# A change to a kernel

A Trainium2 kernel in raw Bass. Each change is traced through the code before it is run; then its result is given, and at the end why.

## The inputs

From the reference program:

~~~python
D_MODEL = 1024
BATCH = 1
SEQ = 512
DEPTH = 2
EPS = 1e-6
MLSTM_HEADS = 4
MLSTM_HEAD_DIM = 128
MLSTM_WIDTH = MLSTM_HEADS * MLSTM_HEAD_DIM
MLSTM_CHUNK = 128
CONV_GROUPS = 4
CONV_CH = D_MODEL // 2
CONV_K = 3
IN0_WIDTH = 4 * MLSTM_WIDTH + 2 * MLSTM_HEADS + 3 * CONV_CH
MIX0_WIDTH = MLSTM_WIDTH + CONV_CH
SB_HEADS = 16
SB_HEAD_DIM = D_MODEL // SB_HEADS
SB_BLOCK = 128
PEER_HEADS = 8
PEER_NKEYS = 128
PEER_EXPERTS = PEER_NKEYS * PEER_NKEYS
PEER_QDIM = 256
PEER_HALF = PEER_QDIM // 2
PEER_TOPK = 16
PEER_TOKEN_BLOCK = 128
kernel_name = "hybrid_mlstm_conv_stickbreak_peer"
_drawn_inputs = setup_inputs
def setup_inputs(seed: int = 0) -> dict:
    key = jax.random.key(seed)
    ks = iter(jax.random.split(key, 40))
    nrm = lambda shape, s: jax.random.normal(next(ks), shape, jnp.float32) * s
    gain = lambda n: 1.0 + 0.02 * jax.random.normal(next(ks), (n,), jnp.float32)
    D = D_MODEL
    inp = {}
    inp["x"] = nrm((BATCH, SEQ, D), 1.0)
    inp["c"] = nrm((BATCH, D), 1.0)
    inp["l0_ada_w"] = nrm((D, 6 * D), 0.2 * D ** -0.5)
    inp["l0_ada_b"] = nrm((6 * D,), 0.01)
    inp["l0_norm_mix"] = gain(D)
    inp["l0_w_in"] = nrm((D, IN0_WIDTH), D ** -0.5)
    inp["l0_b_igate"] = nrm((MLSTM_HEADS,), 0.5)
    inp["l0_b_fgate"] = jnp.linspace(3.0, 6.0, MLSTM_HEADS, dtype=jnp.float32) + nrm((MLSTM_HEADS,), 0.1)
    inp["l0_conv_w"] = nrm((CONV_K, CONV_CH), CONV_K ** -0.5)
    inp["l0_mlstm_norm"] = gain(MLSTM_WIDTH)
    inp["l0_w_out"] = nrm((MIX0_WIDTH, D), MIX0_WIDTH ** -0.5)
    inp["l0_norm_ffn"] = gain(D)
    inp["l0_peer_wq"] = nrm((D, PEER_HEADS * PEER_QDIM), D ** -0.5)
    inp["l0_peer_k1"] = nrm((PEER_NKEYS, PEER_HALF), PEER_HALF ** -0.5)
    inp["l0_peer_k2"] = nrm((PEER_NKEYS, PEER_HALF), PEER_HALF ** -0.5)
    inp["l0_peer_u"] = nrm((PEER_EXPERTS, D), D ** -0.5)
    inp["l0_peer_v"] = nrm((PEER_EXPERTS, D), PEER_HEADS ** -0.5)
    inp["l1_ada_w"] = nrm((D, 6 * D), 0.2 * D ** -0.5)
    inp["l1_ada_b"] = nrm((6 * D,), 0.01)
    inp["l1_norm_mix"] = gain(D)
    inp["l1_w_qkv"] = nrm((D, 3 * D), D ** -0.5)
    inp["l1_q_norm"] = gain(SB_HEAD_DIM)
    inp["l1_k_norm"] = gain(SB_HEAD_DIM)
    inp["l1_w_out"] = nrm((D, D), D ** -0.5)
    inp["l1_norm_ffn"] = gain(D)
    inp["l1_peer_wq"] = nrm((D, PEER_HEADS * PEER_QDIM), D ** -0.5)
    inp["l1_peer_k1"] = nrm((PEER_NKEYS, PEER_HALF), PEER_HALF ** -0.5)
    inp["l1_peer_k2"] = nrm((PEER_NKEYS, PEER_HALF), PEER_HALF ** -0.5)
    inp["l1_peer_u"] = nrm((PEER_EXPERTS, D), D ** -0.5)
    inp["l1_peer_v"] = nrm((PEER_EXPERTS, D), PEER_HEADS ** -0.5)
    return inp
def setup_inputs(seed=0):
    import zlib
    import numpy as np
    out = dict(_drawn_inputs(seed))
    spreads = {}
    factors = {'l0_b_igate': 43.312,
     'l0_mlstm_norm': 2.868,
     'l1_ada_b': 2.75,
     'l1_norm_mix': 3.281,
     'l1_q_norm': 6.577,
     'l1_k_norm': 6.454,
     'l1_norm_ffn': 10.156}
    for name, (base, spread) in spreads.items():
        noise = np.random.default_rng([zlib.crc32(name.encode()), seed]).standard_normal(out[name].shape)
        drawn = base * np.exp(spread * noise) if base else spread * noise
        out[name] = __import__('jax').numpy.asarray(drawn.astype(out[name].dtype))
    for name, factor in factors.items():
        out[name] = (out[name] * factor).astype(out[name].dtype)
    return out
~~~

## The kernel

This version passes the check below. Parts that the changes do not touch are left out, as marked.

~~~python
from contextlib import ExitStack
import concourse.bass as bass
from concourse import mybir
F32 = mybir.dt.float32
F32R = mybir.dt.float32r
BF16 = mybir.dt.bfloat16
U32 = mybir.dt.uint32
ALU = mybir.AluOpType
ACT = mybir.ActivationFunctionType
AX_X = mybir.AxisListType.X
ds = bass.ds
P = 128
SEQ = 512
D = 1024
DC = D // P
EPS = 1e-6
CH = SEQ // P
HEADS = 4
SB_HEADS = 16
HD = D // SB_HEADS
PH = 8
TOPK = 16
NKEYS = 128
GROUP = 8
NGROUP = NKEYS // GROUP
V_TURNS = (NGROUP - 4) // 2
UNIT = 2
U_EARLY, U_GATES = 40, 64
QUAD = 4
LOW_AHEAD = 2
BATCH = 64
NBATCH = SEQ // BATCH
LOWEST = -3.0e38
MASKED = -1.0e30
HEADS_FROM = 13
ADA_FROM = 11
NO_SIGN = 0x7FFFFFFF
N_IN = 29
N_OUT = DC
N_WQ = 2 * PH
N_DENSE = 2 * NKEYS
N_QKV = 3 * DC
IN0 = 0
OUT0 = IN0 + N_IN
# ... lines 45 to 50 left out
N_TILES = DENSE1 + N_DENSE
WQ = (WQ0, WQ1)
DENSE = (DENSE0, DENSE1)
OUTP = (OUT0, OUT1)
RING = 4
LEAD = 3
ADA = 6 * DC
def evacuators():
    dense = "a" * NKEYS + "d" * NKEYS
    layer = "d" * N_OUT + "a" * N_WQ + dense
    return "a" * N_IN + layer + "a" * N_QKV + layer
COUNTS = {"scores": N_WQ, "sc": N_WQ, "ranked": N_WQ, "gate_arg": 1, "gate_exp": 1, "ex": 3, "ex_tp": 3,
# ... lines 63 to 65 left out
NORMS = ("n0", "f0", "n1", "f1")
NORM_COUNTS = {"sq": DC, "acc": DC, "sum": 1, "var": 1, "std": 1, "diag": 2, "rstd": 1, "y": DC, "hi": DC, "lo": DC}
SHIFT = {"n0": (0, 0), "f0": (0, 3 * DC), "n1": (1, 0), "f1": (1, 3 * DC)}
def counted(layer):
    return {name: n * layer for name, n in COUNTS.items()}
def normed(tag, name):
    return NORMS.index(tag) * NORM_COUNTS[name]
EVAC = evacuators()
assert len(EVAC) == N_TILES
def emptied(kind, t):
    return EVAC[:t + 1].count(kind)
def build(nc, stream, x_t, c, ada, ada_b, gains, gate_b, conv_w, mnorm, keys, qk_norm, out_t):
# ... lines 78 to 81 left out
    def sb(name, shape, dt=F32):
        size = mybir.dt.size(dt)
        for n in shape[1:]:
            size *= n
        t = nc.alloc_sbuf_tensor_at(name, shape, dt, offset=place[0])
        place[0] += -(-size // 64) * 64
        assert place[0] <= limit, (name, place[0], limit)
        return t
# ... lines 90 to 101 left out
    mod = sb("mod", [P, 2, ADA])
    adab = sb("adab", [P, 2, ADA])
    gain = sb("gain", [P, 4, DC])
    scol = sb("scol", [P, 4, DC])
    g1p = sb("g1p", [P, 4, DC])
    gateb = sb("gateb", [HEADS, 2])
    convw = sb("convw", [P, HEADS, 3])
    mnormc = sb("mnormc", [P, HEADS])
    qkn = sb("qkn", [P, 2])
    keysT = sb("keysT", [P, 2, 2, NKEYS])
    cvec = sb("cvec", [P, D])
# ... lines 113 to 117 left out
    w_hi = sb("w_hi", [P, RING, D], F32R)
    w_lo = sb("w_lo", [P, RING, D], F32R)
    xT = sb("xT", [P, DC, SEQ])
    h_hi = sb("h_hi", [P, DC, SEQ], F32R)
    h_lo = sb("h_lo", [P, DC, SEQ], F32R)
    arena = place[0]
    KB = 1024
    ada_first = sb("ada_first", [P, 2 * DC, D])
    place[0] = arena + 64 * KB
    sq = sb("sq", [P, 2, SEQ])
    acc = sb("acc", [P, SEQ])
    hw = sb("hw", [P, DC, SEQ])
    place[0] = arena + 64 * KB
    diag = sb("diag", [P, 2, CH, P], F32R)
    assert place[0] <= limit
    place[0] = arena
    qT = sb("qT", [P, HEADS, SEQ])
    kT = sb("kT", [P, HEADS, SEQ])
    vT = sb("vT", [P, HEADS, SEQ])
    oT = sb("oT", [P, HEADS, SEQ])
# ... lines 138 to 140 left out
    chT = sb("chT", [P, HEADS, SEQ])
# ... lines 142 to 211 left out
    g_dram = [nc.dram_tensor(f"g_dram{l}", (NBATCH, P, NKEYS, BATCH), F32, kind="Internal").ap()
              for l in range(2)]
    gel_dram = [nc.dram_tensor(f"gel_dram{l}", (NKEYS, P, SEQ), F32, kind="Internal").ap() for l in range(2)]
    bank = [ctx.enter_context(nc.psum_tensor(f"bank{i}", [P, SEQ], F32)) for i in range(RING)]
    misc = [ctx.enter_context(nc.psum_tensor(f"misc{i}", [P, SEQ], F32)) for i in range(4)]
    sems = {}
    def S(name):
        if name not in sems:
            sems[name] = ctx.enter_context(nc.semaphore(name))
        return sems[name]
    landed = [S(f"landed{i}") for i in range(RING)]
    split_hi, split_lo, tile_done = S("split_hi"), S("split_lo"), S("tile_done")
    emptied_sem = {"a": S("emptied_a"), "d": S("emptied_d")}
    def wait(eng, sem, value):
        if isinstance(value, int) and value <= 0:
            return
        eng.wait_ge(sem, value)
    def zq(h, j, n):
        b = (bank, misc)[h % 2][min(j, 2)]
        return b[:, 0:P] if j == 3 else b[:, n * P:]
    def obank(h):
        return (bank, misc)[h % 2][3]
# ... lines 234 to 237 left out
        def load(i, s):
            sp_.dma_start(raw[:, s, :], stream[ds(i * RING + s, 1), :, :].rearrange("a p n -> p (a n)")
                          ).then_inc(landed[s], 16)
# ... lines 241 to 253 left out
        def link(ins, n=[0]):
            n[0] += 1
            ins.then_inc(S("pool_link"), 1)
            pool.wait_ge(S("pool_link"), n[0])
# ... lines 258 to 277 left out
        def low(t, off=0):
            s = t % RING
            pool.wait_ge(split_hi, t + 1 + off)
            pool.tensor_tensor(w_lo[:, s, :], raw[:, s, :], w_hi[:, s, :].bitcast(F32),
                               ALU.subtract).then_inc(split_lo, 1)
        def lows(first, end):
            wait(pool, split_lo, first)
            rounds = (end - first) // RING
            with pool.Fori(0, rounds) as i:
                for t in range(first, first + RING):
                    low(t, i * RING)
            for t in range(first + rounds * RING, end):
                low(t)
# ... lines 291 to 294 left out
    def _(act):
        def high(t, off=0):
            if t >= N_TILES:
                return
            s = t % RING
            act.wait_ge(landed[s], 16 * (t // RING + 1) + off * (16 // RING))
            wait(act, tile_done, t - RING + 1 + off)
            act.activation(w_hi[:, s, :], raw[:, s, :], ACT.Copy).then_inc(split_hi, 1)
        def link(ins, n=[0]):
            n[0] += 1
            ins.then_inc(S("act_link"), 1)
            act.wait_ge(S("act_link"), n[0])
        def square(tag, k, x_ready):
            act.wait_ge(*x_ready)
            wait(act, S("norm_acc"), normed(tag, "acc") + k - 1)
            act.activation(sq[:, k % 2, :], xT[:, k, :], ACT.Square).then_inc(S("norm_sq"), 1)
        small_in = [(xT[:], x_t), (cvec[:], c.partition_broadcast(P)), (adab[:], ada_b), (gain[:], gains),
                    (gateb[:], gate_b), (convw[:], conv_w), (mnormc[:], mnorm), (keysT[:], keys),
                    (qkn[:], qk_norm)]
        act.dma_start(small_in[0][0], small_in[0][1]).then_inc(S("x_landed"), 16)
        act.dma_start(small_in[1][0], small_in[1][1]).then_inc(S("c_landed"), 16)
        for n in range(4):
            act.dma_start(ada_first[:, 4 * n:4 * n + 4, :],
                          ada[4 * n:4 * n + 4, :, :].rearrange("a p n -> p a n")
                          ).then_inc(S(f"ada_first{n}"), 16)
        for dst, src in small_in[2:]:
            act.dma_start(dst, src).then_inc(S("small_landed"), 16)
        def ada_load(n, off=0):
            wait(act, S("ada_used"), n - 1 + off)
            src = ada[ds(2 * DC + n + off, 1), :, :].rearrange("a p n -> p (a n)")
            act.dma_start(ada_w[:, n % 2, :], src).then_inc(S(f"ada{n % 2}"), 16)
        act.wait_ge(S("const_ready"), 1)
        act.activation(ones_r[:], ones[:], ACT.Copy).then_inc(S("ones_r"), 1)
        act.wait_ge(S("c_landed"), 16)
        act.activation(cvec[:], cvec[:], ACT.Silu).then_inc(S("silu"), 1)
        for k in range(DC):
            square("n0", k, (S("x_landed"), 16))
        for t in range(LEAD):
            high(t)
        ada_load(0)
        ada_load(1)
        def norm(tag):
            l, part = SHIFT[tag]
            act.wait_ge(S("norm_var"), normed(tag, "var") + 1)
            act.activation(root_mean[:], root_mean[:], ACT.Sqrt).then_inc(S("norm_std"), 1)
            for k in range(DC):
                act.wait_ge(S("norm_y"), normed(tag, "y") + k + 1)
                act.activation(h_hi[:, k, :], hw[:, k, :], ACT.Identity, bias=mod[:, l, part + k:part + k + 1]
                               ).then_inc(S("norm_hi"), 1)
        norm("n0")
        def row_log():
            act.wait_ge(S("row_abs"), 1)
            act.preload_act_table_set("natural_log_exp_and_others")
            link(act.activation(t1[:], t1[:], ACT.Exp, scale=-1.0))
            act.activation(t1[:], t1[:], ACT.Ln, bias=1.0).then_inc(S("row_ln"), 1)
        def row_exps():
            act.wait_ge(S("row_m"), 1)
            for k in range(CH):
                mp = small[:, 0, k:k + 1]
                act.activation(iwrow[:, k, :], mrow[:, k, :], ACT.Exp, scale=-1.0, bias=mp)
                act.activation(small[:, 3, k:k + 1], small[:, 1, k:k + 1], ACT.Exp, scale=-1.0, bias=mp)
            act.activation(emrow[:], emrow[:], ACT.Exp, scale=-1.0).then_inc(S("row_exp"), 1)
            act.wait_ge(S("r_tp"), 1)
            for k in range(CH):
                last = act.activation(wrow[:, k, :], rrow[:, k, :], ACT.Exp, bias=small[:, 2, k:k + 1])
            last.then_inc(S("row_w"), 1)
        def head_work(h, step):
            if step == 0:
                act.wait_ge(S("v_tp"), h + 1)
                act.activation(v_nat[:, :, 0:P], misc[3][:].rearrange("p (c n) -> p c n", c=CH),
                               ACT.Copy).then_inc(S("v_nat"), 1)
                act.wait_ge(S("d_arg"), h + 1)
                act.activation(pt[:], pt[:], ACT.Exp, scale=-1.0).then_inc(S("d_exp"), 1)
            elif step == 2:
                act.wait_ge(S("den"), h + 1)
                act.activation(den_w[:, h, :], misc[1][:], ACT.Abs).then_inc(S("den_abs"), 1)
                act.wait_ge(S("hm"), h + 1)
                act.activation(qw[:, h, :], qT[:, h, :], ACT.Square).then_inc(S("hm_sq"), 1)
            elif step == 3:
                act.wait_ge(S("hm_var"), h + 1)
                act.activation(den_w[:, h, :], den_w[:, h, :], ACT.Sqrt).then_inc(S("hm_std"), 1)
        for m in range(N_IN):
            t = IN0 + m
            high(t + LEAD)
            if ADA_FROM <= m < ADA_FROM + 15:
                ada_load(2 * (m - ADA_FROM) + 2)
                ada_load(2 * (m - ADA_FROM) + 3)
            act.wait_ge(tile_done, t + 1)
            b = bank[t % RING]
            e = emptied_sem["a"]
# ... lines 385 to 389 left out
            elif which == 0:
                act.activation(qT[:, k, :], b[:], ACT.Copy, scale=float(P) ** -0.5).then_inc(e, 1)
            elif which == 6:
                act.activation(oT[:, k, :], b[:], ACT.Sigmoid).then_inc(e, 1)
            else:
                act.activation((kT, vT, cbT, ccT, chT)[which - 1][:, k, :], b[:], ACT.Copy).then_inc(e, 1)
            if m == 1:
                row_log()
            if m == 8:
                row_exps()
            if m >= HEADS_FROM:
                head_work(*divmod(m - HEADS_FROM, 4))
        for k in range(HEADS):
            act.wait_ge(S("conv"), k + 1)
            act.activation(h_hi[:, HEADS + k, :], chT[:, k, :], ACT.Copy).then_inc(S("conv_hi"), 1)
        for h in range(HEADS):
            act.wait_ge(S("mix"), h + 1)
            act.activation(h_hi[:, h, :], qT[:, h, :], ACT.Copy).then_inc(S("mix_hi"), 1)
        def projected_out(layer):
            for m in range(N_OUT):
                t = OUTP[layer] + m
                high(t + LEAD)
                square(f"f{layer}", m, (emptied_sem["d"], emptied("d", t)))
        def peer(layer):
            past = counted(layer)
            norm(f"f{layer}")
            def scores_out(m):
                act.wait_ge(S("scores"), past["scores"] + m + 1)
                act.activation(sc[:, m, :, :], misc[m % 2][:].rearrange("p (c n) -> p c n", c=CH),
                               ACT.Copy).then_inc(S("sc"), 1)
            for m in range(N_WQ):
                t = WQ[layer] + m
                high(t + LEAD)
                act.wait_ge(tile_done, t + 1)
                wait(act, S("scores"), past["scores"] + m - 1)
                act.activation(qs[:, m % 2, :], bank[t % RING][:], ACT.Copy
                               ).then_inc(emptied_sem["a"], 1)
                if m:
                    scores_out(m - 1)
# ... lines 429 to 431 left out
            def u_tile(n, off=0):
                t, s = t0 + n, n % 4
                high(t + LEAD, off)
                act.wait_ge(tile_done, t + 1 + off)
                wait(act, stored[s], past["gel_stored"] + 16 * (n // 4) + off * 4)
                act.activation(gel[:, s, :], bank[t % RING][:], ACT.Gelu).then_inc(emptied_sem["a"], 1)
                act.wait_ge(emptied_sem["a"], emptied("a", t) + off)
                act.dma_start(gel_dram[layer][ds(n + off, 1)].rearrange("a p t -> p (a t)"), gel[:, s, :]
                              ).then_inc(stored[s], 16)
# ... lines 441 to 519 left out
        def root(m):
            act.wait_ge(S("qk_var"), m + 1)
            act.activation(qrs[:], qrs[:], ACT.Sqrt).then_inc(S("qk_std"), 1)
        def v_out(k):
            act.wait_ge(S("av_tp"), k + 1)
            act.activation(av[:, :, k * P:(k + 1) * P], misc[k % 2][:].rearrange("p (c n) -> p c n", c=CH),
                           ACT.Copy).then_inc(S("av_out"), 1)
# ... lines 527 to 556 left out
        def stick_highs(h):
            wait(act, S("logw"), CH * h)
            for j in range(CH):
                act.wait_ge(S("sp"), CH * h + j + 1)
                act.activation(sp_hi[:, j, j * P:], sp[:, h % 2, j, j * P:], ACT.Copy
                               ).then_inc(S("sp_hi"), 1)
        def weights(h):
            for j in range(CH):
                act.wait_ge(S("logw"), CH * h + together[j])
                wait(act, S("att_out"), h)
                act.activation(att[:, j, j * P:], zq(h, j, j), ACT.Exp).then_inc(S("att"), 1)
        def mixed(h):
            o = HD * (h % 2)
            act.wait_ge(S("att_out"), h + 1)
            act.activation(h_hi[o:o + HD, h // 2, :], obank(h)[o:o + HD, :], ACT.Copy
                           ).then_inc(S("o_hi"), 1)
# ... lines 573 to 585 left out
        for m in range(DC):
            act.wait_ge(emptied_sem["d"], emptied("d", N_TILES - 1) - DC + m + 1)
            act.dma_start(out_t[:, m, :], xT[:, m, :]).then_inc(S("out_stored"), 16)
    @block.tensor
    def _(pe):
        def tile(t, hi, lo, off=0, ready=None):
            b = bank[t % RING]
            pe.wait_ge(split_lo, t + 1 + off)
            if t >= RING:
                k = EVAC[t - RING]
                pe.wait_ge(emptied_sem[k], emptied(k, t - RING) + off)
            for k in range(DC):
                if ready:
# ... lines 599 to 603 left out
                mm = pe.matmul(b[:], wl, hi(k), start=False, stop=(k == DC - 1))
            mm.then_inc(tile_done, 1)
        def h_tile(t, **kw):
            tile(t, lambda k: h_hi[:, k, :], lambda k: h_lo[:, k, :], **kw)
        def norm(tag):
            pe.wait_ge(S("norm_acc"), normed(tag, "acc") + DC)
            for k in range(CH):
                last = pe.matmul(misc[0][:, k:k + 1], acc[:, k * P:(k + 1) * P], mean[:], start=True, stop=True)
            last.then_inc(S("norm_sum"), 1)
            for n in range(2):
                pe.wait_ge(S("norm_diag"), normed(tag, "diag") + n + 1)
                last = pe.matmul(misc[1][:], ones_r[:], diag[:, n].rearrange("p c t -> p (c t)"), start=(n == 0),
                                 stop=(n == 1))
            last.then_inc(S("norm_rstd"), 1)
        def first_tiles(tag, t0):
            for t in (t0, t0 + 1):
                pe.wait_ge(split_lo, t + 1)
                if t >= RING:
                    pe.wait_ge(emptied_sem[EVAC[t - RING]], emptied(EVAC[t - RING], t - RING))
                for k in range(DC):
                    if t == t0:
                        pe.wait_ge(S("norm_hi"), normed(tag, "hi") + k + 1)
                    w = slice(k * P, (k + 1) * P)
                    pe.matmul(bank[t % RING][:], w_hi[:, t % RING, w], h_hi[:, k, :], start=(k == 0), stop=False)
                    pe.matmul(bank[t % RING][:], w_lo[:, t % RING, w], h_hi[:, k, :], start=False, stop=False)
            for t in (t0, t0 + 1):
                for k in range(DC):
                    if t == t0:
                        pe.wait_ge(S("norm_lo"), normed(tag, "lo") + k + 1)
                    mm = pe.matmul(bank[t % RING][:], w_hi[:, t % RING, k * P:(k + 1) * P], h_lo[:, k, :],
                                   start=False, stop=(k == DC - 1))
                mm.then_inc(tile_done, 1)
        pe.wait_ge(S("const_ready"), 1)
        pe.wait_ge(S("ones_r"), 1)
        norm("n0")
        def head_work(h, step):
            if step == 0:
                wait(pe, S("hm_var"), h)
                for k in range(CH - 1):
                    last = pe.transpose(misc[2][:, k * P:(k + 1) * P], kT[:, h, k * P:(k + 1) * P], ident[:])
                last.then_inc(S("k_tp"), 1)
                for k in range(CH):
                    last = pe.transpose(misc[3][:, k * P:(k + 1) * P], vT[:, h, k * P:(k + 1) * P], ident[:])
                last.then_inc(S("v_tp"), 1)
                pe.matmul(misc[0][:], rowsel[:, h, :], mrow[:], start=True, stop=True).then_inc(S("m_mm"), 1)
                for k in range(CH):
                    c_ = slice(k * P, (k + 1) * P)
                    last = pe.matmul(misc[1][:, c_], kT[:, h, c_], qT[:, h, c_], start=True, stop=True)
                last.then_inc(S("qk_mm"), 1)
            elif step == 1:
                pe.wait_ge(S("kw"), h + 1)
                pe.matmul(misc[2][:], rowsel[:, h, :], iwrow[:], start=True, stop=True
                          ).then_inc(S("iw_mm"), 1)
                pe.wait_ge(S("v_nat"), h + 1)
                pe.wait_ge(S("d_arg"), h + 1)
                for k in range(CH - 1):
                    b = (misc[3], misc[3], misc[0])[k]
                    o = (0, 2 * P, 0)[k]
                    last = pe.matmul(b[:, o:o + 2 * P], k_nat[:, k, :], v_nat[:, k, :], start=True, stop=True)
                last.then_inc(S("state_mm"), 1)
            elif step == 2:
                pe.wait_ge(S("pt"), h + 1)
                pe.wait_ge(S("qw"), h + 1)
                pe.wait_ge(S("state"), h + 1)
                for b, vn, st, done in ((misc[1], lambda k: ones[:], P, "den"),
                                        (misc[2], lambda k: v_nat[:, k, 0:P], 0, "num")):
                    for k in range(CH):
                        c_ = slice(k * P, (k + 1) * P)
                        last = pe.matmul(b[:, c_], vn(k), pt[:, c_], start=True, stop=(k == 0))
                        if k:
                            last = pe.matmul(b[:, c_], state[:, k - 1, st:st + P], qw[:, h, c_],
                                             start=False, stop=True)
                    last.then_inc(S(done), 1)
                pe.matmul(misc[0][:], rowsel[:, h, :], emrow[:], start=True, stop=True
                          ).then_inc(S("em_mm"), 1)
            else:
                pe.wait_ge(S("hm_sq"), h + 1)
                pe.matmul(misc[3][:], ones[:], qw[:, h, :], start=True, stop=True).then_inc(S("hm_ss"), 1)
        for m in range(N_IN):
            if m == 0:
                first_tiles("n0", IN0)
            elif m >= 2:
                h_tile(IN0 + m)
            if m == 5:
                pe.wait_ge(S("row_r"), 1)
                for k in range(CH):
                    last = pe.transpose(misc[0][:, k * HEADS:(k + 1) * HEADS], rrow[:, k, :],
                                        ident[0:HEADS, 0:HEADS])
# ... lines 692 to 702 left out
                last.then_inc(S("w_tp"), 1)
            if m == HEADS_FROM:
                pe.wait_ge(S("cols"), 3)
                pe.wait_ge(emptied_sem["a"], emptied("a", IN0 + 12))
            if m >= HEADS_FROM:
                head_work(*divmod(m - HEADS_FROM, 4))
        def mixed_ready(k):
            if k < HEADS:
                pe.wait_ge(S("mix_lo"), k + 1)
            else:
                pe.wait_ge(S("conv_lo"), k - HEADS + 1)
        for m in range(N_OUT):
            h_tile(OUT0 + m, ready=mixed_ready if m == 0 else None)
        def peer(layer):
            past = counted(layer)
            norm(f"f{layer}")
            def scores(m):
                pe.wait_ge(emptied_sem["a"], emptied("a", WQ[layer] + m))
                wait(pe, S("sc"), past["sc"] + m - 1)
                for k in range(CH):
                    last = pe.matmul(misc[m % 2][:, k * P:(k + 1) * P], qs[:, m % 2, k * P:(k + 1) * P],
                                     keysT[:, layer, m % 2, :], start=True, stop=True)
                last.then_inc(S("scores"), 1)
            for m in range(N_WQ):
                if m == 0:
                    first_tiles(f"f{layer}", WQ[layer])
                elif m >= 2:
                    h_tile(WQ[layer] + m)
                if m:
                    scores(m - 1)
            scores(N_WQ - 1)
            t0 = DENSE[layer]
            for n in range(4):
                h_tile(t0 + n)
            with pe.Fori(0, (U_EARLY - 4) // 4) as i:
                for n in range(4, 8):
                    h_tile(t0 + n, off=i * 4)
            for n in range(3):
                pe.wait_ge(S("ex"), past["ex"] + n + 1)
                for k in range(CH):
                    last = pe.transpose(misc[n][:, k * P:(k + 1) * P],
                                        ex[:, n, k, :, :].rearrange("p h k -> p (h k)"), ident[:])
                last.then_inc(S("ex_tp"), 1)
            with pe.Fori(0, U_GATES // 4) as i:
                for q in range(8):
                    if q % 2 == 0:
                        h_tile(t0 + U_EARLY + q // 2, off=i * 4)
                    pe.wait_ge(S("one"), past["one"] + i * 8 + q + 1)
                    pe.wait_ge(S("g_out"), past["g_out"] + i * 8 + q + 1)
                    for u in range(QUAD):
                        for n in range(2):
                            last = pe.matmul(misc[q % 4][:, u * P:(u + 1) * P], hot[:, q % 2, 0, u, :],
                                             plane[:, q % 2, n, u, :], start=(n == 0), stop=(n == 1))
                    last.then_inc(S("g_mm"), 1)
            for n in range(U_EARLY + U_GATES, NKEYS):
                h_tile(t0 + n)
            def v_tiles(g, i=0, turn=0):
                pe.wait_ge(S("acted"), past["acted"] + GROUP * (g + 1) + (i * 16 if turn else 0))
                for k in range(GROUP):
                    tile(t0 + NKEYS + g * GROUP + k, lambda b: a_hi[:, g % 2, b, :],
                         lambda b: a_lo[:, g % 2, b, :], off=i * 16 if turn else 0)
            v_tiles(0)
            with pe.Fori(0, V_TURNS) as i:
                for half in range(2):
                    v_tiles(1 + half, i, 1)
            for g in range(1 + 2 * V_TURNS, NGROUP):
                v_tiles(g)
        peer(0)
        norm("n1")
        def square_sums(m):
            pe.wait_ge(emptied_sem["a"], emptied("a", QKV1 + m))
            wait(pe, S("qk_var"), m - 1)
            pe.matmul(misc[2 + m % 2][:], halfones[:], qsq[:, m % 2, :], start=True, stop=True
                      ).then_inc(S("qk_ss"), 1)
# ... lines 777 to 842 left out
    def _(dve):
        links = [0]
        def link(ins):
            links[0] += 1
            ins.then_inc(S("dve_link"), 1)
            dve.wait_ge(S("dve_link"), links[0])
        def ada_dot(n, dst, off=0):
            s = n % 2
            dve.wait_ge(S(f"ada{s}"), 16 * (n // 2 + 1) + (off * 8))
            dve.tensor_tensor_reduce(ada_w[:, s, :], ada_w[:, s, :], cvec[:], 1.0, 0.0, ALU.mult, ALU.add,
                                     dst).then_inc(S("ada_used"), 1)
        def columns(n, l, part):
            dve.scalar_tensor_tensor(out=scol[:, n, :], in0=mod[:, l, part + DC:part + 2 * DC], scalar=1.0,
                                     in1=gain[:, n, :], op0=ALU.add, op1=ALU.mult)
        def add_square(tag, k):
            dve.wait_ge(S("norm_sq"), normed(tag, "sq") + k + 1)
            if k == 0:
                dve.tensor_copy(acc[:], sq[:, 0, :]).then_inc(S("norm_acc"), 1)
            else:
                dve.wait_ge(S("norm_acc"), normed(tag, "acc") + k)
                dve.tensor_tensor(acc[:], acc[:], sq[:, k % 2, :], ALU.add).then_inc(S("norm_acc"), 1)
        def root(tag):
            dve.wait_ge(S("norm_sum"), normed(tag, "sum") + 1)
            dve.tensor_scalar(root_mean[:], misc[0][:, 0:CH], EPS, None, ALU.add).then_inc(S("norm_var"), 1)
            dve.wait_ge(S("norm_std"), normed(tag, "std") + 1)
            link(dve.reciprocal(root_mean[:], root_mean[:]))
            wide = [P, CH, P]
            spread = (ident[:].unsqueeze(1).to_broadcast(wide), root_mean[:].unsqueeze(2).to_broadcast(wide))
            dve.tensor_tensor(diag[:, 0], *spread, ALU.mult).then_inc(S("norm_diag"), 1)
            link(dve.tensor_tensor(acc[:].rearrange("p (c t) -> p c t", c=CH), *spread, ALU.mult))
            dve.wait_ge(S("norm_diag"), normed(tag, "diag") + 1)
            dve.tensor_tensor(diag[:, 1], acc[:].rearrange("p (c t) -> p c t", c=CH), diag[:, 0].bitcast(F32),
                              ALU.subtract).then_inc(S("norm_diag"), 1)
            dve.wait_ge(S("norm_rstd"), normed(tag, "rstd") + 1)
        def norm(tag, n):
            l, part = SHIFT[tag]
            for k in range(DC):
                dve.scalar_tensor_tensor(out=hw[:, k, :], in0=xT[:, k, :], scalar=scol[:, n, k:k + 1], in1=misc[1][:],
                                         op0=ALU.mult, op1=ALU.mult).then_inc(S("norm_y"), 1)
            for k in range(DC):
                dve.wait_ge(S("norm_y"), normed(tag, "y") + k + 1)
                dve.wait_ge(S("norm_hi"), normed(tag, "hi") + k + 1)
                dve.scalar_tensor_tensor(out=h_lo[:, k, :], in0=hw[:, k, :], scalar=mod[:, l, part + k:part + k + 1],
                                         in1=h_hi[:, k, :].bitcast(F32), op0=ALU.add, op1=ALU.subtract
                                         ).then_inc(S("norm_lo"), 1)
        def x_update(t, m, n, off=0):
            dve.wait_ge(tile_done, t + 1 + off)
            if emptied("d", t) > DC:
                dve.wait_ge(emptied_sem["d"], emptied("d", t) - DC + off)
            dve.scalar_tensor_tensor(out=xT[:, m, :], in0=bank[t % RING][:], scalar=g1p[:, n, m:m + 1],
                                     in1=xT[:, m, :], op0=ALU.mult, op1=ALU.add
                                     ).then_inc(emptied_sem["d"], 1)
        dve.wait_ge(S("silu"), 1)
        for k in range(DC):
            add_square("n0", k)
        for n in range(2 * DC):
            if n % 4 == 0:
                dve.wait_ge(S(f"ada_first{n // 4}"), 16)
            last = dve.tensor_tensor_reduce(ada_first[:, n, :], ada_first[:, n, :], cvec[:], 1.0, 0.0,
                                            ALU.mult, ALU.add, mod[:, 0, n:n + 1])
        link(last)
        dve.wait_ge(S("small_landed"), 16 * 7)
        link(dve.tensor_tensor(mod[:, 0, 0:2 * DC], mod[:, 0, 0:2 * DC], adab[:, 0, 0:2 * DC], ALU.add))
        columns(0, 0, 0)
        dve.wait_ge(S("x_landed"), 16)
        link(dve.tensor_scalar(qkn[:, 0:1], qkn[:, 0:1], float(HD) ** -0.5, None, ALU.mult))
        root("n0")
        norm("n0", 0)
        dve.wait_ge(emptied_sem["a"], 1)
        dve.tensor_scalar(li[:], li[:], gateb[:, 0:1], None, ALU.add)
        link(dve.tensor_scalar(lf[:], lf[:], gateb[:, 1:2], None, ALU.add))
        dve.tensor_scalar(t1[:].bitcast(U32), lf[:].bitcast(U32), NO_SIGN, None, ALU.bitwise_and
                          ).then_inc(S("row_abs"), 1)
        H = P // 2
# ... lines 917 to 921 left out
        link(dve.scalar_tensor_tensor(out=scanb[:, 0, :, H:], in0=lf[:], scalar=0.0, in1=t1[:],
                                      op0=ALU.min, op1=ALU.subtract))
        def scan(buf, op):
            for n in range(7):
                a, b, w = n % 2, (n + 1) % 2, 1 << n
                link(dve.tensor_tensor(buf[:, b, :, H:], buf[:, a, :, H:], buf[:, a, :, H - w:H + P - w], op))
# ... lines 928 to 952 left out
        def by_chunk(ap):
            return ap.rearrange("p (c n) -> p c n", c=CH)
        def head_work(h, step):
            w0, w1, w2, hm = pt[:], qw[:, h, :], den_w[:, h, :], qT[:, h, :]
            if step == 0:
                dve.wait_ge(S("k_tp"), h + 1)
                for k in range(CH - 1):
                    last = dve.tensor_scalar(k_nat[:, k, :], misc[2][:, k * P:(k + 1) * P],
                                             gcols[:, 1, k, h:h + 1], None, ALU.mult)
                last.then_inc(S("kw"), 1)
                dve.wait_ge(S("m_mm"), h + 1)
                link(dve.tensor_tensor(by_chunk(w0), by_chunk(misc[0][:]),
                                       gcols[:, 0, :, h:h + 1].to_broadcast([P, CH, P]), ALU.subtract))
                dve.tensor_scalar(w0, w0, 0.0, None, ALU.max).then_inc(S("d_arg"), 1)
                dve.wait_ge(S("d_exp"), h + 1)
                dve.wait_ge(S("qk_mm"), h + 1)
                link(dve.tensor_tensor(w0, w0, misc[1][:], ALU.mult))
                dve.tensor_tensor(by_chunk(w0), by_chunk(w0), causal[:].unsqueeze(1).to_broadcast([P, CH, P]),
                                  ALU.mult).then_inc(S("pt"), 1)
            elif step == 1:
                dve.wait_ge(S("iw_mm"), h + 1)
                dve.tensor_tensor(w1, qT[:, h, :], misc[2][:], ALU.mult).then_inc(S("qw"), 1)
                dve.wait_ge(S("state_mm"), h + 1)
                link(dve.tensor_copy(state[:, 0, :], misc[3][:, 0:2 * P]))
                for k in range(1, CH - 1):
                    src = misc[3][:, 2 * P:] if k == 1 else misc[0][:, 0:2 * P]
                    last = dve.scalar_tensor_tensor(out=state[:, k, :], in0=state[:, k - 1, :],
                                                    scalar=decay_b[:, h, k:k + 1], in1=src, op0=ALU.mult,
                                                    op1=ALU.add)
                    if k < CH - 2:
                        link(last)
                last.then_inc(S("state"), 1)
            elif step == 2:
                dve.wait_ge(S("den_abs"), h + 1)
                dve.wait_ge(S("em_mm"), h + 1)
                link(dve.tensor_tensor(w2, w2, misc[0][:], ALU.max))
                link(dve.reciprocal(w2, w2))
                dve.wait_ge(S("num"), h + 1)
                dve.tensor_tensor(hm, misc[2][:], w2, ALU.mult).then_inc(S("hm"), 1)
            else:
                dve.wait_ge(S("hm"), h + 1)
                dve.wait_ge(S("hm_ss"), h + 1)
                dve.tensor_scalar(w2, misc[3][:], 1.0 / P, EPS, ALU.mult, ALU.add).then_inc(S("hm_var"), 1)
                dve.wait_ge(S("hm_std"), h + 1)
                link(dve.reciprocal(w2, w2))
                link(dve.tensor_tensor(hm, hm, w2, ALU.mult))
        def convolve(k):
            dve.wait_ge(emptied_sem["a"], 22 + k)
            u, y = ccT[:, k, :], chT[:, k, :]
            link(dve.tensor_tensor(u, ccT[:, k, :], chT[:, k, :], ALU.mult))
            link(dve.tensor_scalar(y, u, convw[:, k, 2:3], None, ALU.mult))
            for n in (1, 2):
                link(dve.scalar_tensor_tensor(out=chT[:, k, n:], in0=ccT[:, k, 0:SEQ - n],
                                              scalar=convw[:, k, 2 - n:3 - n], in1=chT[:, k, n:],
                                              op0=ALU.mult, op1=ALU.add))
            dve.tensor_tensor(y, y, cbT[:, k, :], ALU.mult).then_inc(S("conv"), 1)
        for m in range(ADA_FROM, N_IN):
            if m < ADA_FROM + 16:
                for n in (2 * (m - ADA_FROM), 2 * (m - ADA_FROM) + 1):
                    ada_dot(n, mod[:, 0, 2 * DC + n:2 * DC + n + 1])
            if m >= HEADS_FROM:
                head_work(*divmod(m - HEADS_FROM, 4))
            if m >= N_IN - HEADS:
                convolve(m - N_IN + HEADS)
        dve.wait_ge(S("ada_used"), 4 * DC)
        link(dve.tensor_tensor(mod[:, 0, 2 * DC:], mod[:, 0, 2 * DC:], adab[:, 0, 2 * DC:], ALU.add))
        dve.tensor_scalar(g1p[:, 0, :], mod[:, 0, 2 * DC:3 * DC], 1.0, None, ALU.add)
        dve.tensor_scalar(g1p[:, 1, :], mod[:, 0, 5 * DC:6 * DC], 1.0, None, ALU.add)
        columns(1, 0, 3 * DC)
        dve.wait_ge(emptied_sem["a"], N_IN)
        for h in range(HEADS):
            dve.scalar_tensor_tensor(out=qT[:, h, :], in0=qT[:, h, :], scalar=mnormc[:, h:h + 1],
                                     in1=oT[:, h, :], op0=ALU.mult, op1=ALU.mult).then_inc(S("mix"), 1)
        for k in range(HEADS):
            dve.wait_ge(S("conv_hi"), k + 1)
            dve.tensor_tensor(h_lo[:, HEADS + k, :], chT[:, k, :], h_hi[:, HEADS + k, :].bitcast(F32),
                              ALU.subtract).then_inc(S("conv_lo"), 1)
        for h in range(HEADS):
            dve.wait_ge(S("mix"), h + 1)
            dve.wait_ge(S("mix_hi"), h + 1)
            dve.tensor_tensor(h_lo[:, h, :], qT[:, h, :], h_hi[:, h, :].bitcast(F32), ALU.subtract
                              ).then_inc(S("mix_lo"), 1)
        def output(layer):
            for m in range(N_OUT):
                x_update(OUTP[layer] + m, m, 2 * layer)
                if m:
                    add_square(f"f{layer}", m - 1)
            add_square(f"f{layer}", N_OUT - 1)
            root(f"f{layer}")
# ... lines 1042 to 1044 left out
            def step(instructions):
                for ins in instructions:
                    last = ins()
                link(last)
# ... lines 1049 to 1102 left out
            def low(t, off):
                s = t % RING
                dve.wait_ge(split_hi, t + 1 + off)
                dve.tensor_tensor(w_lo[:, s, :], raw[:, s, :], w_hi[:, s, :].bitcast(F32),
                                  ALU.subtract).then_inc(split_lo, 1)
# ... lines 1108 to 1196 left out
        def stick_lows(h):
            for j in range(CH):
                dve.wait_ge(S("sp_hi"), CH * h + j + 1)
                dve.tensor_tensor(sp_lo[:, j, j * P:], sp[:, h % 2, j, j * P:], sp_hi[:, j, j * P:].bitcast(F32),
                                  ALU.subtract).then_inc(S("sp_lo"), 1)
        def mixed_low(h):
            o = HD * (h % 2)
            dve.wait_ge(S("o_hi"), h + 1)
            dve.tensor_tensor(h_lo[o:o + HD, h // 2, :], obank(h)[o:o + HD, :],
                              h_hi[o:o + HD, h // 2, :].bitcast(F32), ALU.subtract).then_inc(S("o_lo"), 1)
# ... lines 1207 to 1219 left out
def kernel(**inputs):
# ... lines 1221 to 1224 left out
    def tiles(w):
        return w.reshape(DC, P, -1, P).transpose(2, 1, 0, 3).reshape(-1, P, D)
    def expert_tiles(u, v):
        ut = u.reshape(P, NKEYS, DC, P).transpose(1, 3, 2, 0).reshape(NGROUP, GROUP, P, D)
        vt = v.reshape(P, NGROUP, GROUP, DC, P).transpose(1, 3, 0, 2, 4).reshape(NGROUP, DC, P, D)
        return [ut.reshape(-1, P, D), vt.reshape(-1, P, D)]
    def col(v, n=D):
        return v.reshape(n // P, P).T
    w_in = a["l0_w_in"]
    W = HEADS * P
# ... lines 1235 to 1257 left out
    args = [nc.dram_tensor(k + "_dram", v.shape, F32, kind="ExternalInput").ap() for k, v in data.items()]
    out_t = nc.dram_tensor("out_dram", (P, DC, SEQ), F32, kind="ExternalOutput").ap()
# ... lines 1260 to 1263 left out
~~~

## The check

Each version is built for the chip and then run in the instruction-level simulator with its race detector on. The run must end, and the outputs must be finite and agree with the reference within bounds. A version can fail by a data race, a semaphore race, a deadlock, NaN or inf, wrong values, a read of memory that it has not written, or a refusal by the build. The simulator fills memory that was never written with NaN and refuses most reads of bytes that still belong to an earlier tile.

## Change 1, to the kernel above

~~~diff
--- before.py
+++ after.py
@@ -122,7 +122,7 @@
     h_lo = sb("h_lo", [P, DC, SEQ], F32R)
     arena = place[0]
     KB = 1024
-    ada_first = sb("ada_first", [P, 2 * DC, D])
+    ada_first = sb("ada_first", [P, DC, 2, D])
     place[0] = arena + 64 * KB
     sq = sb("sq", [P, 2, SEQ])
     acc = sb("acc", [P, SEQ])
@@ -313,12 +313,11 @@
                     (qkn[:], qk_norm)]
         act.dma_start(small_in[0][0], small_in[0][1]).then_inc(S("x_landed"), 16)
         act.dma_start(small_in[1][0], small_in[1][1]).then_inc(S("c_landed"), 16)
-        for n in range(4):
-            act.dma_start(ada_first[:, 4 * n:4 * n + 4, :],
-                          ada[4 * n:4 * n + 4, :, :].rearrange("a p n -> p a n")
-                          ).then_inc(S(f"ada_first{n}"), 16)
         for dst, src in small_in[2:]:
             act.dma_start(dst, src).then_inc(S("small_landed"), 16)
+        for k in range(DC):
+            act.dma_start(ada_first[:, k, :, :], ada[0:2 * DC].rearrange("(s k) p n -> k p s n", s=2)[k]
+                          ).then_inc(S(f"ada_first{k}"), 16)
         def ada_load(n, off=0):
             wait(act, S("ada_used"), n - 1 + off)
             src = ada[ds(2 * DC + n + off, 1), :, :].rearrange("a p n -> p (a n)")
@@ -329,7 +328,7 @@
         act.activation(cvec[:], cvec[:], ACT.Silu).then_inc(S("silu"), 1)
         for k in range(DC):
             square("n0", k, (S("x_landed"), 16))
-        for t in range(LEAD):
+        for t in range(RING):
             high(t)
         ada_load(0)
         ada_load(1)
@@ -375,7 +374,8 @@
                 act.activation(den_w[:, h, :], den_w[:, h, :], ACT.Sqrt).then_inc(S("hm_std"), 1)
         for m in range(N_IN):
             t = IN0 + m
-            high(t + LEAD)
+            if m:
+                high(t + LEAD)
             if ADA_FROM <= m < ADA_FROM + 15:
                 ada_load(2 * (m - ADA_FROM) + 2)
                 ada_load(2 * (m - ADA_FROM) + 3)
@@ -397,18 +397,24 @@
                 row_log()
             if m == 8:
                 row_exps()
-            if m >= HEADS_FROM:
+            if HEADS_FROM <= m < N_IN - 1:
                 head_work(*divmod(m - HEADS_FROM, 4))
+        def mixed(h):
+            act.wait_ge(S("mix"), h + 1)
+            act.activation(h_hi[:, h, :], qT[:, h, :], ACT.Copy).then_inc(S("mix_hi"), 1)
+        high(OUT0 + LEAD)
         for k in range(HEADS):
             act.wait_ge(S("conv"), k + 1)
             act.activation(h_hi[:, HEADS + k, :], chT[:, k, :], ACT.Copy).then_inc(S("conv_hi"), 1)
-        for h in range(HEADS):
-            act.wait_ge(S("mix"), h + 1)
-            act.activation(h_hi[:, h, :], qT[:, h, :], ACT.Copy).then_inc(S("mix_hi"), 1)
+        for h in range(HEADS - 1):
+            mixed(h)
+        head_work(HEADS - 1, 3)
+        mixed(HEADS - 1)
         def projected_out(layer):
             for m in range(N_OUT):
                 t = OUTP[layer] + m
-                high(t + LEAD)
+                if m or layer:
+                    high(t + LEAD)
                 square(f"f{layer}", m, (emptied_sem["d"], emptied("d", t)))
         def peer(layer):
             past = counted(layer)
@@ -615,24 +621,41 @@
                 last = pe.matmul(misc[1][:], ones_r[:], diag[:, n].rearrange("p c t -> p (c t)"), start=(n == 0),
                                  stop=(n == 1))
             last.then_inc(S("norm_rstd"), 1)
+        def begin(t):
+            pe.wait_ge(split_lo, t + 1)
+            if t >= RING:
+                pe.wait_ge(emptied_sem[EVAC[t - RING]], emptied(EVAC[t - RING], t - RING))
+        def highs(t, k, first):
+            w = slice(k * P, (k + 1) * P)
+            pe.matmul(bank[t % RING][:], w_hi[:, t % RING, w], h_hi[:, k, :], start=first, stop=False)
+            pe.matmul(bank[t % RING][:], w_lo[:, t % RING, w], h_hi[:, k, :], start=False, stop=False)
+        def lows(t, k, last):
+            mm = pe.matmul(bank[t % RING][:], w_hi[:, t % RING, k * P:(k + 1) * P], h_lo[:, k, :], start=False,
+                           stop=last)
+            if last:
+                mm.then_inc(tile_done, 1)
         def first_tiles(tag, t0):
             for t in (t0, t0 + 1):
-                pe.wait_ge(split_lo, t + 1)
-                if t >= RING:
-                    pe.wait_ge(emptied_sem[EVAC[t - RING]], emptied(EVAC[t - RING], t - RING))
+                begin(t)
                 for k in range(DC):
                     if t == t0:
                         pe.wait_ge(S("norm_hi"), normed(tag, "hi") + k + 1)
-                    w = slice(k * P, (k + 1) * P)
-                    pe.matmul(bank[t % RING][:], w_hi[:, t % RING, w], h_hi[:, k, :], start=(k == 0), stop=False)
-                    pe.matmul(bank[t % RING][:], w_lo[:, t % RING, w], h_hi[:, k, :], start=False, stop=False)
+                    highs(t, k, k == 0)
             for t in (t0, t0 + 1):
                 for k in range(DC):
                     if t == t0:
                         pe.wait_ge(S("norm_lo"), normed(tag, "lo") + k + 1)
-                    mm = pe.matmul(bank[t % RING][:], w_hi[:, t % RING, k * P:(k + 1) * P], h_lo[:, k, :],
-                                   start=False, stop=(k == DC - 1))
-                mm.then_inc(tile_done, 1)
+                    lows(t, k, k == DC - 1)
+        def ring_by_rows(t0, ks, hi_ready, lo_ready):
+            for n, k in enumerate(ks):
+                hi_ready(k)
+                for t in range(t0, t0 + RING):
+                    if n == 0:
+                        begin(t)
+                    highs(t, k, n == 0)
+                lo_ready(k)
+                for t in range(t0, t0 + RING):
+                    lows(t, k, n == DC - 1)
         pe.wait_ge(S("const_ready"), 1)
         pe.wait_ge(S("ones_r"), 1)
         norm("n0")
@@ -681,8 +704,9 @@
                 pe.matmul(misc[3][:], ones[:], qw[:, h, :], start=True, stop=True).then_inc(S("hm_ss"), 1)
         for m in range(N_IN):
             if m == 0:
-                first_tiles("n0", IN0)
-            elif m >= 2:
+                ring_by_rows(IN0, range(DC), lambda k: pe.wait_ge(S("norm_hi"), normed("n0", "hi") + k + 1),
+                             lambda k: pe.wait_ge(S("norm_lo"), normed("n0", "lo") + k + 1))
+            elif m >= RING:
                 h_tile(IN0 + m)
             if m == 5:
                 pe.wait_ge(S("row_r"), 1)
@@ -706,13 +730,19 @@
                 pe.wait_ge(emptied_sem["a"], emptied("a", IN0 + 12))
             if m >= HEADS_FROM:
                 head_work(*divmod(m - HEADS_FROM, 4))
-        def mixed_ready(k):
+        def mixed_high(k):
+            if k < HEADS:
+                pe.wait_ge(S("mix_hi"), k + 1)
+            else:
+                pe.wait_ge(S("conv_hi"), k - HEADS + 1)
+        def mixed_low(k):
             if k < HEADS:
                 pe.wait_ge(S("mix_lo"), k + 1)
             else:
                 pe.wait_ge(S("conv_lo"), k - HEADS + 1)
-        for m in range(N_OUT):
-            h_tile(OUT0 + m, ready=mixed_ready if m == 0 else None)
+        ring_by_rows(OUT0, [*range(HEADS, DC), *range(HEADS)], mixed_high, mixed_low)
+        for m in range(RING, N_OUT):
+            h_tile(OUT0 + m)
         def peer(layer):
             past = counted(layer)
             norm(f"f{layer}")
@@ -895,19 +925,30 @@
         dve.wait_ge(S("silu"), 1)
         for k in range(DC):
             add_square("n0", k)
-        for n in range(2 * DC):
-            if n % 4 == 0:
-                dve.wait_ge(S(f"ada_first{n // 4}"), 16)
-            last = dve.tensor_tensor_reduce(ada_first[:, n, :], ada_first[:, n, :], cvec[:], 1.0, 0.0,
-                                            ALU.mult, ALU.add, mod[:, 0, n:n + 1])
-        link(last)
         dve.wait_ge(S("small_landed"), 16 * 7)
-        link(dve.tensor_tensor(mod[:, 0, 0:2 * DC], mod[:, 0, 0:2 * DC], adab[:, 0, 0:2 * DC], ALU.add))
-        columns(0, 0, 0)
-        dve.wait_ge(S("x_landed"), 16)
         link(dve.tensor_scalar(qkn[:, 0:1], qkn[:, 0:1], float(HD) ** -0.5, None, ALU.mult))
         root("n0")
-        norm("n0", 0)
+        def first_low(k):
+            dve.wait_ge(S("norm_hi"), normed("n0", "hi") + k + 1)
+            dve.scalar_tensor_tensor(out=h_lo[:, k, :], in0=hw[:, k, :], scalar=mod[:, 0, k:k + 1],
+                                     in1=h_hi[:, k, :].bitcast(F32), op0=ALU.add, op1=ALU.subtract
+                                     ).then_inc(S("norm_lo"), 1)
+        for k in range(DC):
+            dve.wait_ge(S(f"ada_first{k}"), 16)
+            for n in range(2):
+                last = dve.tensor_tensor_reduce(ada_first[:, k, n, :], ada_first[:, k, n, :], cvec[:], 1.0, 0.0,
+                                                ALU.mult, ALU.add, mod[:, 0, n * DC + k:n * DC + k + 1])
+            link(last)
+            dve.tensor_tensor(mod[:, 0, k:k + 1], mod[:, 0, k:k + 1], adab[:, 0, k:k + 1], ALU.add)
+            link(dve.tensor_tensor(mod[:, 0, DC + k:DC + k + 1], mod[:, 0, DC + k:DC + k + 1],
+                                   adab[:, 0, DC + k:DC + k + 1], ALU.add))
+            link(dve.scalar_tensor_tensor(out=scol[:, 0, k:k + 1], in0=mod[:, 0, DC + k:DC + k + 1], scalar=1.0,
+                                          in1=gain[:, 0, k:k + 1], op0=ALU.add, op1=ALU.mult))
+            dve.scalar_tensor_tensor(out=hw[:, k, :], in0=xT[:, k, :], scalar=scol[:, 0, k:k + 1], in1=misc[1][:],
+                                     op0=ALU.mult, op1=ALU.mult).then_inc(S("norm_y"), 1)
+            if k:
+                first_low(k - 1)
+        first_low(DC - 1)
         dve.wait_ge(emptied_sem["a"], 1)
         dve.tensor_scalar(li[:], li[:], gateb[:, 0:1], None, ALU.add)
         link(dve.tensor_scalar(lf[:], lf[:], gateb[:, 1:2], None, ALU.add))
@@ -993,9 +1034,25 @@
                 dve.wait_ge(S("hm"), h + 1)
                 dve.wait_ge(S("hm_ss"), h + 1)
                 dve.tensor_scalar(w2, misc[3][:], 1.0 / P, EPS, ALU.mult, ALU.add).then_inc(S("hm_var"), 1)
+                if h == HEADS - 1:
+                    for k in range(HEADS):
+                        dve.wait_ge(S("conv_hi"), k + 1)
+                        dve.tensor_tensor(h_lo[:, HEADS + k, :], chT[:, k, :], h_hi[:, HEADS + k, :].bitcast(F32),
+                                          ALU.subtract).then_inc(S("conv_lo"), 1)
+                    for k in range(HEADS - 1):
+                        mix_low(k)
                 dve.wait_ge(S("hm_std"), h + 1)
                 link(dve.reciprocal(w2, w2))
                 link(dve.tensor_tensor(hm, hm, w2, ALU.mult))
+        def mix(h):
+            dve.wait_ge(emptied_sem["a"], N_IN - HEADS + h + 1)
+            dve.scalar_tensor_tensor(out=qT[:, h, :], in0=qT[:, h, :], scalar=mnormc[:, h:h + 1],
+                                     in1=oT[:, h, :], op0=ALU.mult, op1=ALU.mult).then_inc(S("mix"), 1)
+        def mix_low(h):
+            dve.wait_ge(S("mix"), h + 1)
+            dve.wait_ge(S("mix_hi"), h + 1)
+            dve.tensor_tensor(h_lo[:, h, :], qT[:, h, :], h_hi[:, h, :].bitcast(F32), ALU.subtract
+                              ).then_inc(S("mix_lo"), 1)
         def convolve(k):
             dve.wait_ge(emptied_sem["a"], 22 + k)
             u, y = ccT[:, k, :], chT[:, k, :]
@@ -1010,28 +1067,19 @@
             if m < ADA_FROM + 16:
                 for n in (2 * (m - ADA_FROM), 2 * (m - ADA_FROM) + 1):
                     ada_dot(n, mod[:, 0, 2 * DC + n:2 * DC + n + 1])
+            if N_IN - HEADS < m:
+                mix(m - N_IN + HEADS - 1)
             if m >= HEADS_FROM:
                 head_work(*divmod(m - HEADS_FROM, 4))
-            if m >= N_IN - HEADS:
-                convolve(m - N_IN + HEADS)
+            if 22 <= m < 22 + HEADS:
+                convolve(m - 22)
+        mix(HEADS - 1)
+        mix_low(HEADS - 1)
         dve.wait_ge(S("ada_used"), 4 * DC)
         link(dve.tensor_tensor(mod[:, 0, 2 * DC:], mod[:, 0, 2 * DC:], adab[:, 0, 2 * DC:], ALU.add))
+        columns(1, 0, 3 * DC)
         dve.tensor_scalar(g1p[:, 0, :], mod[:, 0, 2 * DC:3 * DC], 1.0, None, ALU.add)
-        dve.tensor_scalar(g1p[:, 1, :], mod[:, 0, 5 * DC:6 * DC], 1.0, None, ALU.add)
-        columns(1, 0, 3 * DC)
-        dve.wait_ge(emptied_sem["a"], N_IN)
-        for h in range(HEADS):
-            dve.scalar_tensor_tensor(out=qT[:, h, :], in0=qT[:, h, :], scalar=mnormc[:, h:h + 1],
-                                     in1=oT[:, h, :], op0=ALU.mult, op1=ALU.mult).then_inc(S("mix"), 1)
-        for k in range(HEADS):
-            dve.wait_ge(S("conv_hi"), k + 1)
-            dve.tensor_tensor(h_lo[:, HEADS + k, :], chT[:, k, :], h_hi[:, HEADS + k, :].bitcast(F32),
-                              ALU.subtract).then_inc(S("conv_lo"), 1)
-        for h in range(HEADS):
-            dve.wait_ge(S("mix"), h + 1)
-            dve.wait_ge(S("mix_hi"), h + 1)
-            dve.tensor_tensor(h_lo[:, h, :], qT[:, h, :], h_hi[:, h, :].bitcast(F32), ALU.subtract
-                              ).then_inc(S("mix_lo"), 1)
+        link(dve.tensor_scalar(g1p[:, 1, :], mod[:, 0, 5 * DC:6 * DC], 1.0, None, ALU.add))
         def output(layer):
             for m in range(N_OUT):
                 x_update(OUTP[layer] + m, m, 2 * layer)
~~~

### Trace

1. The hunks, in order.
- `ada_first` becomes `[P, DC, 2, D]`, 64 KB as before.
- ACT issues the small loads first, then eight `ada_first{k}` loads.
- ACT runs `high(0..3)` up front and skips `high(t + LEAD)` at m=0.
- ACT leaves head_work(3,3) out of the loop, runs `high(OUT0 + LEAD)`, the conv copies, mixed(0..2), head_work(3,3) and mixed(3). Projected_out(0) skips its m=0 high.
- PE gets `begin`, `highs`, `lows` and `ring_by_rows`, used for tiles 0..3 and 29..32 in banks 0..3. Readiness waits are split into high and low.
- DVE runs root before the ada dots and does one k at a time (dots, mod, scol, hw, h_lo).
- DVE head_work(3,3) now holds the conv and mix lows. `mix`/`mix_low` are added, convolve moves to m=22..25, and columns/g1p are reordered.

2. The `ada_first` load. `"(s k) p n -> k p s n"` with s=2 puts row s*8+k at [k][s], of shape [128, 2, 1024]. The destination `ada_first[:, k, :, :]` has the same shape. The dots write `mod[:, 0, n * DC + k]`, which is row n*8+k. For k=0 these are rows 0 and 8, for k=3 rows 3 and 11, for k=7 rows 7 and 15. All 16 rows are covered once. Each semaphore takes one DMA and its full 16 is waited for, as the Trainium skill's DMA page requires for landed data.

3. The small loads. `small_in[2:]` has seven entries and DVE waits `16 * 7` before reading qkn, adab and gain. That is the full sum, so every one has landed. DVE loses its wait on `x_landed`. Is its read of xT still ordered? ACT's square waits `x_landed` 16 and increments norm_sq, and add_square waits norm_sq, so the order reaches DVE through ACT.

4. Root before the dots. `diag` (4 KB at arena+64 KB) lies over `sq`. DVE writes diag after norm_sum, which follows norm_acc 8, hence after every read of sq. `ada_first` ends at arena+64 KB exactly, so the DMAs in flight touch neither diag, acc nor hw.

5. The DVE loop, k=0. It waits ada_first0, runs two dots and links. Two mod additions follow, the second linked; DVE is FIFO, so that covers the first. scol is linked, hw is written and norm_y becomes 1. ACT waits norm_y 1 and reads hw[0] and mod[0]. At k=1, norm_y becomes 2 and first_low(0) waits norm_hi 1. It no longer waits norm_y, but ACT raised norm_hi only after norm_y 1, which orders the read of hw. At k=7 norm_y is 8, then come first_low(6) and first_low(7) with norm_hi 8. No wait asks for a later increment of its own engine. Totals are 8 for norm_y, norm_hi and norm_lo, matching NORM_COUNTS.

6. Can qT or another arena buffer be written while DVE still reads ada_first? ACT evacuates tile 0 after tile_done 1. The last lows follow norm_lo 8, and DVE increments that after its last dot. What Pool places in the arena is partly left out and is not guessed at.

7. Starting the ring. `high(3)` computes tile_done 0, which `wait` skips, and needs landed[3] at 16. PE's begin(0..3) needs split_lo 1..4, Pool's low(3) needs split_hi 4, and ACT gives it before norm("n0"). At k=0 each bank gets one start=True; the last lows give tile_done 1, 2, 3, 4 in order. Four open groups sit in four different banks, so no start clears another's bits. At ACT m=1, high(4) needs tile_done 1. PE then goes on at m=4 with h_tile(4), needing split_lo 5 and emptied_a 1. Highs issued: 0..3, then 4..31 for m=1..28, then 32, then from projected_out(0) at m=1, 33. None is missing or doubled. Pool's schedule between lows is partly left out; the printed `lows` runs them in order.

8. The second ring, t=29..32. begin(32) needs split_lo 33, hence high(32). That waits tile_done 29, which PE raises before head_work(3,3), so ACT is not held by the later PE work. begin(29..32) needs emptied_a 26..29, all done by ACT's m=28 evacuation. ks is 4,5,6,7,0,1,2,3: n=0 starts at k=4, n=7 ends at k=3, giving tile_done 30..33.

9. Overwriting h_hi and h_lo. ACT writes h_hi[4..7] only after high(32) has waited tile_done 29, so every input tile has been read. DVE's h_lo writes wait conv_hi or mix_hi, which lie behind the same wait. PE waits conv_hi/mix_hi before highs and conv_lo/mix_lo before lows, slice by slice.

10. A cycle at head 3, step 3? PE: tile 28, hm_sq 4 (ACT at m=27), hm_ss 4. DVE: hm 4, hm_ss 4, hm_var 4, then conv_hi 1..4. ACT gives those after high(32), with conv 1..4 raised by DVE at m=22..25. DVE then waits mix_hi 1..3; ACT's mixed(0..2) need mix 1..3, raised at m=26, 27, 28 before this head_work. ACT then takes hm_var 4, Sqrt and hm_std 4; DVE finishes, mix(3) raises mix to 4, ACT gives mix_hi 4 and mix_low(3) ends it. No cycle.

11. mix(h) waits emptied_a 26+h. oT is `which == 6`, and the order gates, q, k, v, cb, cc, ch, o puts oT[h] at tile 25+h, count 26+h. The divmod that sets `which` is left out, but `22 + k` for chT agrees. At DVE m=26, mix(0) needs ACT's m=25 evacuation, which ACT reaches after head_work(2,3), whose hm_var 3 DVE gave at m=24. At m=28, mix(2) needs count 28, which ACT reaches before its head_work(3,2). qT[h] is final by then: its multiply is linked at m=16, 20 and 24, and for h=3 just before mix(3).

12. Convolve(k) at m=22+k waits 22+k, and ACT's m=21+k evacuation precedes its own head_work. It uses only slices k of cbT, ccT and chT, with cb and cc evacuated earlier.

13. Names. `mix_low` is bound before the DVE loop calls head_work. ACT's second `mixed` is defined after the last use of the first. `first_tiles` later looks up `begin`, `highs` and `lows`; a rebinding could only stand in left-out lines.

14. The tail. columns, g1p 0 and the linked g1p 1 run after the linked mod addition, and x_update reads g1p after that link. ACT's first f0 square waits emptied_d 1, which follows tile 29, hence mix_lo 4 and all mLSTM reads. sq may therefore be reused.

15. Weighing. Nothing printed fails. The riskiest new access is the DVE write of h_lo[4..7] inside head_work(3,3); `high(OUT0 + LEAD)` with its wait for tile_done 29, before conv_hi, closes it. What remains is Pool's and SP's left-out order. The forecast is that the version passes.

Verdict before the run: it passes the check (chance of passing: 86 in 100).

### Result

The version passed the check.

## Why change 1 passed

A near version failed with a data race:

~~~text
RaceCondition: Single-core race (core 0)
READ(g1p_65) without proper synchronization with prior op WRITE(g1p_65) which is DVE instruction #293, but this READ is only synchronized with DVE instructions through #292.
Prior Instruction I-13801 : DVE TensorScalarPtr wait:S[dve_link]>=103 out=[dt.float32@g1p_65_set:[[32, 128], [1, 8]]] in=[dt.float32@mod_61_set+16:[[96, 128], [1, 8]], 1] op0=AluOpType.add reverse0=False op1=AluOpType.bypass reverse1=False apply_transpose=False is_tensor_scalar_addr=False is_scalar_tensor_tensor=False is_tensor_tensor_scan=False negate_second_output=False 
[cut]
~~~

From that version to this one:

~~~diff
--- before.py
+++ after.py
@@ -1078,7 +1078,7 @@
         dve.wait_ge(S("ada_used"), 4 * DC)
         link(dve.tensor_tensor(mod[:, 0, 2 * DC:], mod[:, 0, 2 * DC:], adab[:, 0, 2 * DC:], ALU.add))
+        columns(1, 0, 3 * DC)
         dve.tensor_scalar(g1p[:, 0, :], mod[:, 0, 2 * DC:3 * DC], 1.0, None, ALU.add)
-        dve.tensor_scalar(g1p[:, 1, :], mod[:, 0, 5 * DC:6 * DC], 1.0, None, ALU.add)
-        columns(1, 0, 3 * DC)
+        link(dve.tensor_scalar(g1p[:, 1, :], mod[:, 0, 5 * DC:6 * DC], 1.0, None, ALU.add))
         def output(layer):
             for m in range(N_OUT):
~~~

The easiest thing to break is the producer-to-reader order for `g1p`. In the kernel before the change, the `g1p` writes were followed by the `S("mix")` increments and then by `dve.wait_ge(S("mix"), h + 1)`. Those waits proved the earlier Vector writes complete. The change moves that block ahead of them, so `output(0)` now follows almost directly. Its first `x_update` waits on `tile_done`, which PE raises, and that chain rests only on DVE increments made before the `g1p` writes.

The passing version ends the group with `link(dve.tensor_scalar(g1p[:, 1, :], ...))`. Its increment and wait cover that write, the earlier `g1p[:, 0, :]` write and `columns(1, 0, 3 * DC)`.

The near version had no link after the one on the `mod` addition. Its message names a write of `g1p_65` from `mod_61_set+16`, which is `mod[:, 0, 2 * DC:3 * DC]`. That is DVE instruction #293, with the reader synchronized only through #292, the linked addition. The reader is cut off; likely it is the first `x_update`.

The rule comes from the message, and the Trainium skill's Vector engine page agrees that a same-engine read-after-write is not safe by queue order. That page also says one intervening DVE op removed the measured stale read. Two stood between here, so harm on a chip is open and not run.

The trace in hindsight. The forecast was right. Step 14 decided it: it names `columns`, the `g1p` 0 write and the linked `g1p` 1 write, and puts the read in `x_update` after that link. It did not say that the removed `mix` waits had given this order before, and step 15 named the `h_lo[4..7]` write as riskiest instead. The clean run settles, for the simulator, the doubt about Pool's and SP's left-out order in steps 6, 7 and 15. It also settles the rebinding left open in step 13 and the `which` order inferred in step 11 from left-out lines.

To carry over. When a block holding semaphore increments and waits is moved ahead of unrelated writes on the same Vector queue, list the writes those waits also covered, and find for each the link that still stands before its first reader.
